# A change to a kernel

A Trainium2 kernel in raw Bass for eight cores. Each change is traced through the code before it is run; then its result is given, and at the end why.

## The inputs

From the reference program:

~~~python
D_MODEL = 1024
BATCH = 1
SEQ = 2048
DEPTH = 1
CHUNK = 64
N_MIXERS = 4
EXPAND = 2
D_INNER = EXPAND * D_MODEL
EPS = 1e-6
CONV_K = 31
FOX_HEAD_DIM = 128
FOX_HEADS = D_INNER // FOX_HEAD_DIM
QUERY_BLOCK = 128
GLA_HEADS = 4
GLA_KEY_DIM = D_INNER // 2
GLA_DK = GLA_KEY_DIM // GLA_HEADS
GLA_DV = D_INNER // GLA_HEADS
GLA_GATE_RANK = 16
GLA_GATE_NORM = 16.0
LRU_CONV_K = 4
LRU_BLOCKS = 16
LRU_BLOCK_W = D_INNER // LRU_BLOCKS
LRU_C = 8.0
kernel_name = "hybrid_interleaved_conv_fox_gla_rglru"
_drawn_inputs = setup_inputs
def setup_inputs(seed: int = 0) -> dict:
    key = jax.random.key(seed)
    ks = iter(jax.random.split(key, 40))
    f32 = jnp.float32
    def nrm(shape, scale):
        return jax.random.normal(next(ks), shape, f32) * scale
    def gain(shape):
        return 1.0 + nrm(shape, 0.01)
    n0, n1, n2, n3 = _count(0), _count(1), _count(2), _count(3)
    E, D = D_INNER, D_MODEL
    a0 = jax.random.uniform(next(ks), (n3, E), f32, 0.9, 0.999)
    s = a0 ** (1.0 / LRU_C)
    lam = jnp.log(s) - jnp.log1p(-s)
    return {
        "x": nrm((BATCH, SEQ, D), 1.0),
        "norm_g": gain((DEPTH, D)),
        "final_g": gain((D,)),
        "conv_w_in": nrm((n0, D, 3 * E), D ** -0.5),
        "conv_w_dw": nrm((n0, CONV_K, E), CONV_K ** -0.5),
        "conv_b_dw": nrm((n0, E), 0.02),
        "conv_ln_g": gain((n0, E)),
        "conv_ln_b": nrm((n0, E), 0.02),
        "conv_w_out": nrm((n0, E, D), E ** -0.5),
        "fox_w_in": nrm((n1, D, 4 * E + FOX_HEADS), D ** -0.5),
        "fox_b_f": 2.0 + nrm((n1, FOX_HEADS), 0.5),
        "fox_w_out": nrm((n1, E, D), E ** -0.5),
        "gla_w_in": nrm((n2, D, 2 * GLA_KEY_DIM + 2 * E), D ** -0.5),
        "gla_w_g1": nrm((n2, D, GLA_GATE_RANK), D ** -0.5),
        "gla_w_g2": nrm((n2, GLA_GATE_RANK, GLA_KEY_DIM), GLA_GATE_RANK ** -0.5),
        "gla_b_g": nrm((n2, GLA_KEY_DIM), 0.02),
        "gla_gn_g": gain((n2, GLA_DV)),
        "gla_w_out": nrm((n2, E, D), E ** -0.5),
        "lru_w_in": nrm((n3, D, 2 * E), D ** -0.5),
        "lru_w_conv": nrm((n3, LRU_CONV_K, E), LRU_CONV_K ** -0.5),
        "lru_b_conv": nrm((n3, E), 0.02),
        "lru_w_a": nrm((n3, LRU_BLOCKS, LRU_BLOCK_W, LRU_BLOCK_W), LRU_BLOCK_W ** -0.5),
        "lru_b_a": nrm((n3, E), 0.02),
        "lru_w_x": nrm((n3, LRU_BLOCKS, LRU_BLOCK_W, LRU_BLOCK_W), LRU_BLOCK_W ** -0.5),
        "lru_b_x": nrm((n3, E), 0.02),
        "lru_lam": lam,
        "lru_w_out": nrm((n3, E, D), E ** -0.5),
    }
def setup_inputs(seed=0):
    import zlib
    import numpy as np
    out = dict(_drawn_inputs(seed))
    spreads = {}
    factors = {'norm_g': 24.663,
     'final_g': 200.0,
     'conv_b_dw': 46.43,
     'conv_ln_g': 200.0,
     'conv_ln_b': 129.333}
    for name, (base, spread) in spreads.items():
        noise = np.random.default_rng([zlib.crc32(name.encode()), seed]).standard_normal(out[name].shape)
        drawn = base * np.exp(spread * noise) if base else spread * noise
        out[name] = __import__('jax').numpy.asarray(drawn.astype(out[name].dtype))
    for name, factor in factors.items():
        out[name] = (out[name] * factor).astype(out[name].dtype)
    return out
~~~

## The kernel

This version passes the check below.

~~~python
from contextlib import ExitStack
import concourse.bass as bass
from concourse import mybir
CORES = 8
P = 128
SEQ = 2048
D = 1024
E = 2048
TAPS = 31
EPS = 1e-6
BLOCKS = E // P
PAIRS = BLOCKS // 2
KD = D // P
TOK = SEQ // CORES
TILES = TOK // P
PAD = 32
T = PAD + TOK
FIRST = PAD - (TAPS - 1)
X_PIECES = 4
KX = KD // X_PIECES
XC = 96
X_COLS = T // XC
BANK = 512
PART_A, PART_B, PART_G = 0, 1, 2
GATES_AFTER_PAIR = (0, 1, 1, 1, 1, 1, 1, 1)
FULL_CHUNKS = (0,)
FULL_GATES = tuple(range(6, 16))
ACT_TAPS = 14
DVE_TAPS = TAPS - ACT_TAPS
ADDS = ACT_TAPS // 2
ACT_STEP, DVE_STEP = 3.3, 3.3
LOOK = 3
RAW, SPLIT, PROD, PACC, SQ, UBANKS = 6, 7, 4, 6, 4, 4
POOL_LO = tuple(range(SPLIT))
POOL_LO_FIRST = 3
SHIFT_PAIRS = 2
CENTER_PAIRS = 3
MERGE_AT = 8
Y_GROUPS = [(0, 1), (1, 2)] + [(c, c + 2) for c in range(2, BLOCKS, 2)]
LAST_K = 4
def chunk_order():
    order, gates = [], iter(range(BLOCKS))
    for p in range(PAIRS):
        for blk in (2 * p, 2 * p + 1):
            order += [(PART_B, blk), (PART_A, blk)]
        order += [(PART_G, next(gates)) for _ in range(GATES_AFTER_PAIR[p])]
    return order + [(PART_G, blk) for blk in gates]
ORDER = chunk_order()
N_IN = len(ORDER)
N_ALL = N_IN + BLOCKS
AT = {chunk: i for i, chunk in enumerate(ORDER)}
FULL = [i < N_IN and (i in FULL_CHUNKS or ORDER[i][0] == PART_G and ORDER[i][1] in FULL_GATES) for i in range(N_ALL)]
RAW_GATES = sum(GATES_AFTER_PAIR[:PAIRS - 1])
def nth_split(i):
    return i - sum(FULL[:i])
SPLIT_CHUNKS = [i for i in range(N_ALL) if not FULL[i]]
EARLY = SPLIT_CHUNKS[nth_split(N_IN) + SPLIT - 1] + 1
def lo_on_pool(i):
    return i >= N_IN and i - N_IN in POOL_LO
def nth_lo(i):
    return sum(lo_on_pool(j) == lo_on_pool(i) for j in SPLIT_CHUNKS if j < i)
TAP, MERGE, CENTER = "tap", "merge", "center"
def conv_order():
    order = []
    for p in range(PAIRS):
        for n in range(2 * DVE_TAPS):
            order.append((TAP, p, n // 2, n % 2))
            if p and n == MERGE_AT:
                order += [(MERGE, p - 1, 0, side) for side in range(2)]
            if p == CENTER_PAIRS and n > MERGE_AT and (n - MERGE_AT) % 3 == 0 and (n - MERGE_AT) // 3 <= CENTER_PAIRS:
                order.append((CENTER, (n - MERGE_AT) // 3 - 1, 0, 0))
    return order + [(MERGE, PAIRS - 1, 0, side) for side in range(2)]
CONV = conv_order()
CONV_AT = {step: n for n, step in enumerate(CONV)}
def paced(count, budget, ready, fixed, cost):
    done, until, left = 0, [], 0.0
    for step in range(N_IN):
        left = min(left, 0.0) + budget - fixed(step)
        while done < count and left > 0 and ready(done) <= step:
            done, left = done + 1, left - cost
        until.append(done)
    return until
def split_next(step):
    return not FULL[step + LOOK] and not lo_on_pool(step + LOOK)
ACT_UNTIL = paced(2 * ACT_TAPS * PAIRS, ACT_STEP, lambda n: AT[PART_A, 2 * (n // (2 * ACT_TAPS)) + 1] + 2,
                  lambda i: 0.95 * (not FULL[i + LOOK]) + 0.28 * (ORDER[i][0] != PART_A), 0.41)
def dve_ready(n):
    what, p, _, _ = CONV[n]
    if what == MERGE:
        return next((i + 2 for i in range(N_IN) if ACT_UNTIL[i] >= 2 * ACT_TAPS * (p + 1)), N_IN)
    return AT[PART_A, 2 * p + 1] + 1
DVE_UNTIL = paced(len(CONV), DVE_STEP, dve_ready,
                  lambda i: 1.14 * split_next(i) + 0.37 * (ORDER[i][0] == PART_A), 0.40)
def step_of(n):
    return next((i for i in range(N_IN) if DVE_UNTIL[i] > n), N_IN)
def centered_at(p):
    return CONV_AT[(CENTER, p, 0, 0) if p < CENTER_PAIRS else (MERGE, p, 0, 1)]
SHIFT_STEP = step_of(CONV_AT[MERGE, SHIFT_PAIRS - 1, 0, 1]) + 1
SQUARE_STEP = [max(step_of(centered_at(p)) + 1, step_of(centered_at(0)) + 1 + p) for p in range(PAIRS)]
SUM_STEP = [step + 1 for step in SQUARE_STEP]
assert SHIFT_STEP + 2 <= step_of(CONV_AT[TAP, CENTER_PAIRS, 0, 0]) < N_IN
def conv_block_kernel(nc, xT, x_rows, ident_in, vec_in, w_dw, final_g, w_in, w_out, out):
    f32, f32r = mybir.dt.float32, mybir.dt.float32r
    ALU, ACT = mybir.AluOpType, mybir.ActivationFunctionType
    ctx = ExitStack()
    with ctx:
        base = 16512
        used = [base]
        def place(name, cols, dtype, at=None):
            if at is None:
                at = used[0]
                used[0] = at + 4 * cols
            return nc.alloc_sbuf_tensor_at(name, [P, cols], dtype, offset=at)
        act_at = used[0]
        x_sb = place("x_sb", KD * T, f32)
        h = place("h", KD * T, f32)
        h_hi = place("h_hi", KD * T, f32r)
        h_lo = place("h_lo", KD * T, f32r)
        w_raw = place("w_raw", RAW * D, f32)
        w_hi = place("w_hi", SPLIT * D, f32r)
        w_lo = place("w_lo", SPLIT * D, f32r)
        v_at = used[0]
        v = place("v", BLOCKS * T, f32)
        sig = place("sig", 2 * T, f32)
        prod_at = used[0]
        prod = place("prod", PROD * 2 * TOK, f32)
        pacc = place("pacc", PACC * 2 * TOK, f32)
        c_at = used[0]
        conv = place("conv", BLOCKS * TOK, f32)
        gate = place("gate", BLOCKS * TOK, f32)
        ident = place("ident", P, f32)
        wdw = place("wdw", BLOCKS * TAPS, f32)
        vec = place("vec", 3 * BLOCKS + KD, f32)
        ones = place("ones", P, f32)
        ones_e = place("ones_e", P, f32)
        ones_s = place("ones_s", P, f32)
        shift = place("shift", TOK, f32)
        msq = place("msq", TOK, f32)
        diag = place("diag", X_COLS * XC, f32)
        stat = place("stat", 64, f32)
        assert used[0] <= 229344, used[0]
        x_sq = place("x_sq", KD * T, f32, c_at)
        x_sum = place("x_sum", T, f32, prod_at)
        y_hi = place("y_hi", BLOCKS * TOK, f32r, act_at)
        y_lo = place("y_lo", BLOCKS * TOK, f32r, act_at + 4 * BLOCKS * TOK)
        rows = place("rows", TILES * D, f32, v_at)
        fin_g = place("fin_g", D, f32, v_at + 4 * TILES * D)
        sq = place("sq", SQ * 2 * TOK, f32)
        var_bc = place("var_bc", TOK, f32)
        assert used[0] <= 229344, used[0]
        bdw, lng, lnb, nrm = vec[:, 0:16], vec[:, 16:32], vec[:, 32:48], vec[:, 48:56]
        half4, x_eps, x_r = stat[:, 0:4], stat[0:XC, 4:4 + X_COLS], stat[0:XC, 8:8 + X_COLS]
        v_var, v_eps, v_r = stat[:, 24:24 + TILES], stat[:, 12:12 + TILES], stat[:, 14:14 + TILES]
        row_ss, row_eps, row_r = stat[:, 16:20], stat[:, 20:22], stat[:, 22:24]
        u = [ctx.enter_context(nc.psum_tensor(f"u{n}", [P, BANK], f32)) for n in range(UBANKS)]
        acc = [ctx.enter_context(nc.psum_tensor(f"acc{n}", [P, BANK], f32)) for n in range(2)]
        bc_ps = ctx.enter_context(nc.psum_tensor("bc_ps", [P, BANK], f32))
        col_ps = ctx.enter_context(nc.psum_tensor("col_ps", [P, BANK], f32))
        def part(t, n, size):
            return t[:, n * size:(n + 1) * size]
        def hk(t, k, lo=FIRST):
            return t[:, k * T + lo:(k + 1) * T]
        def stationary(t, i, k):
            at = (nth_split(i) % SPLIT) * D + k * P
            return t[:, at:at + P]
        def tap(c, k):
            return v[:, c * T + FIRST + k:c * T + FIRST + k + TOK]
        def weight(c, k):
            return wdw[:, c * TAPS + k:c * TAPS + k + 1]
        def blocks_in(t, g):
            lo, hi = Y_GROUPS[g]
            return t[:, lo * TOK:hi * TOK]
        def blocks_of(t):
            return t.rearrange("p (c t) -> p c t", t=TOK)
        def over(ps, n):
            return ps.unsqueeze(1).broadcast_to([P, n, TOK])
        def sem(name):
            return ctx.enter_context(nc.semaphore(name))
        vec_in_sem, ident_loaded, wdw_in, fin_in = sem("vec_in"), sem("ident_in"), sem("wdw_in"), sem("fin_in")
        x_in = [sem(f"x_in{n}") for n in range(X_PIECES)]
        w_in_sem = [sem(f"w_in{n}") for n in range(RAW)]
        rows_in, rows_out = [sem(f"rows_in{n}") for n in range(TILES)], sem("rows_out")
        const_set, x_squared, x_added, x_col = sem("const_set"), sem("x_squared"), sem("x_added"), sem("x_col")
        x_eps_set, x_rstd, x_diag, x_bc = sem("x_eps_set"), sem("x_rstd"), sem("x_diag"), sem("x_bc")
        x_gained, h_set, h_hi_set, h_lo_set = sem("x_gained"), sem("h_set"), sem("h_hi_set"), sem("h_lo_set")
        hi_set, lo_set, lo_set_pool, mm_done = sem("hi_set"), sem("lo_set"), sem("lo_set_pool"), sem("mm_done")
        sig_ready, v_ready, gate_ready, raw_silu = sem("sig_ready"), sem("v_ready"), sem("gate_ready"), sem("raw_silu")
        prod_ready, pool_added, tap_done = sem("prod_ready"), sem("pool_added"), sem("tap_done")
        conv_done, shift_bc, shift_set, centered = sem("conv_done"), sem("shift_bc"), sem("shift_set"), sem("centered")
        squared, square_used, mean_sq = sem("squared"), sem("square_used"), sem("mean_sq")
        var_set, var_col = sem("var_set"), sem("var_col")
        v_eps_set, v_rstd, v_diag, v_bc = sem("v_eps_set"), sem("v_rstd"), sem("v_diag"), sem("v_bc")
        mean_off, scaled, swished, gated = sem("mean_off"), sem("scaled"), sem("swished"), sem("gated")
        y_hi_set, y_lo_set, out_done = sem("y_hi_set"), sem("y_lo_set"), sem("out_done")
        fin_scaled, summed, row_sq = sem("fin_scaled"), sem("summed"), sem("row_sq")
        row_eps_set, row_rstd, row_done = sem("row_eps_set"), sem("row_rstd"), sem("row_done")
        def wait_loaded(eng, i):
            eng.wait_ge(w_in_sem[i % RAW], 16 * (i // RAW + 1))
        def wait_lo(eng, i):
            eng.wait_ge(lo_set_pool if lo_on_pool(i) else lo_set, nth_lo(i) + 1)
        def wait_used(eng, i):
            eng.wait_ge(mm_done, i + 1)
        def wait_drained(eng, i):
            kind, blk = ORDER[i]
            eng.wait_ge({PART_A: v_ready, PART_B: sig_ready, PART_G: gate_ready}[kind], blk + 1)
        def free_split_slot(eng, i):
            n = nth_split(i)
            if n >= SPLIT:
                wait_used(eng, SPLIT_CHUNKS[n - SPLIT])
        def adds_through(p, j, side):
            return 2 * ADDS * p + 2 * (j - 1) + side + 1
        def taps_through(p, j, side):
            return 2 * DVE_TAPS * p + 2 * j + side + 1
        def wait_centered(eng, p):
            if p < CENTER_PAIRS:
                eng.wait_ge(centered, p + 1)
            else:
                eng.wait_ge(conv_done, 2 * p + 2)
        block = ctx.enter_context(nc.Block())
        @block.sync
        def _(sp):
            def load_w(i):
                if i >= RAW:
                    wait_used(sp, i - RAW) if FULL[i - RAW] else wait_lo(sp, i - RAW)
                if i < N_IN:
                    kind, blk = ORDER[i]
                    src = w_in[kind * BLOCKS + blk]
                else:
                    src = w_out[i - N_IN]
                sp.dma_start(part(w_raw, i % RAW, D), src).then_inc(w_in_sem[i % RAW], 16)
            sp.dma_start(vec[:, :], vec_in).then_inc(vec_in_sem, 16)
            for n in range(X_PIECES):
                sp.dma_start(part(x_sb, n, KX * T), xT[n]).then_inc(x_in[n], 16)
            load_w(0)
            sp.dma_start(ident[:, :], ident_in).then_inc(ident_loaded, 16)
            load_w(1)
            sp.dma_start(wdw[:, :], w_dw).then_inc(wdw_in, 16)
            for i in range(2, N_ALL - LAST_K):
                load_w(i)
            sp.wait_ge(conv_done, BLOCKS)
            sp.dma_start(fin_g[:, :], final_g.partition_broadcast(P)).then_inc(fin_in, 16)
            for t in range(TILES):
                sp.dma_start(part(rows, t, D), x_rows[t * P:(t + 1) * P, :]).then_inc(rows_in[t], 16)
            for i in range(N_ALL - LAST_K, N_ALL):
                load_w(i)
            for t in range(TILES):
                for b in range(2):
                    sp.wait_ge(row_done, 2 * t + b + 1)
                    sp.dma_start(out[t * P:(t + 1) * P, b * BANK:(b + 1) * BANK],
                                 part(rows, 2 * t + b, BANK)).then_inc(rows_out, 16)
            sp.wait_ge(rows_out, 2 * TILES * 16)
        @block.scalar
        def _(act):
            def make_hi(i):
                if FULL[i]:
                    return
                wait_loaded(act, i)
                free_split_slot(act, i)
                nc.scalar.activation(part(w_hi, nth_split(i) % SPLIT, D), part(w_raw, i % RAW, D), ACT.Copy)\
                  .then_inc(hi_set, 1)
            def drain(i):
                kind, blk = ORDER[i]
                if kind == PART_A:
                    return
                act.wait_ge(mm_done, i + 1)
                if kind == PART_B:
                    if blk >= 2:
                        act.wait_ge(v_ready, blk - 1)
                    nc.scalar.activation(part(sig, blk % 2, T)[:, FIRST:T], u[i % UBANKS][:, FIRST:T], ACT.Sigmoid)\
                      .then_inc(sig_ready, 1)
                else:
                    nc.scalar.activation(part(gate, blk, TOK), u[i % UBANKS][:, 0:TOK],
                                         ACT.Copy if blk < RAW_GATES else ACT.Silu).then_inc(gate_ready, 1)
            def products(lo, hi):
                for r in range(lo, hi):
                    p, n = r // (2 * ACT_TAPS), r % (2 * ACT_TAPS)
                    j, s, side = n // 4, n % 4 // 2, n % 2
                    c, k = 2 * p + s, 2 * j + side
                    if k == 0:
                        act.wait_ge(v_ready, c + 1)
                        if c >= PACC:
                            act.wait_ge(conv_done, c - PACC + 1)
                    if j == 0:
                        dst = part(pacc, c % PACC, 2 * TOK)
                    else:
                        fill = 2 * (ADDS - 1) * p + 2 * (j - 1) + s
                        if side == 0 and fill >= PROD:
                            p0, n0 = (fill - PROD) // (2 * (ADDS - 1)), (fill - PROD) % (2 * (ADDS - 1))
                            act.wait_ge(pool_added, adds_through(p0, n0 // 2 + 1, n0 % 2))
                        dst = part(prod, fill % PROD, 2 * TOK)
                    dst = dst[:, side * TOK:(side + 1) * TOK]
                    if k == 0:
                        nc.scalar.activation(dst, tap(c, k), ACT.Identity, scale=weight(c, k), bias=bdw[:, c:c + 1])\
                          .then_inc(prod_ready, 1)
                    else:
                        nc.scalar.activation(dst, tap(c, k), ACT.Copy, scale=weight(c, k)).then_inc(prod_ready, 1)
            def square(p):
                wait_centered(act, p)
                if p >= SQ:
                    act.wait_ge(square_used, p - SQ + 1)
                nc.scalar.activation(part(sq, p % SQ, 2 * TOK), part(conv, p, 2 * TOK), ACT.Square).then_inc(squared, 1)
            for n in range(X_PIECES):
                act.wait_ge(x_in[n], 16)
                nc.scalar.activation(part(x_sq, n, KX * T), part(x_sb, n, KX * T), ACT.Square).then_inc(x_squared, 1)
            for i in range(LOOK - 1):
                make_hi(i)
            for n in range(X_PIECES):
                act.wait_ge(h_set, n + 1)
                nc.scalar.activation(part(h_hi, n, KX * T), part(h, n, KX * T), ACT.Copy).then_inc(h_hi_set, 1)
            make_hi(LOOK - 1)
            act.wait_ge(wdw_in, 16)
            for i in range(N_IN):
                if i:
                    drain(i - 1)
                make_hi(i + LOOK)
                products(ACT_UNTIL[i - 1] if i else 0, ACT_UNTIL[i])
                if i == SHIFT_STEP + 1:
                    act.wait_ge(shift_bc, 1)
                    nc.scalar.activation(shift[:, :], bc_ps[:, 0:TOK], ACT.Copy).then_inc(shift_set, 1)
                for p in range(PAIRS):
                    if SQUARE_STEP[p] == i:
                        square(p)
            drain(N_IN - 1)
            products(ACT_UNTIL[N_IN - 1], 2 * ACT_TAPS * PAIRS)
            for p in range(PAIRS - 1):
                if SQUARE_STEP[p] >= N_IN:
                    square(p)
            for i in range(N_IN + LOOK, EARLY):
                make_hi(i)
            act.wait_ge(gate_ready, RAW_GATES)
            nc.scalar.activation(gate[:, 0:RAW_GATES * TOK], gate[:, 0:RAW_GATES * TOK], ACT.Silu).then_inc(raw_silu, 1)
            square(PAIRS - 1)
            act.wait_ge(square_used, PAIRS)
            nc.scalar.activation(msq[:, :], bc_ps[:, 0:TOK], ACT.Square).then_inc(mean_sq, 1)
            def swish(g):
                act.wait_ge(scaled, g + 1)
                for c in range(*Y_GROUPS[g]):
                    nc.scalar.activation(part(conv, c, TOK), part(conv, c, TOK), ACT.Silu,
                                         scale=lng[:, c:c + 1], bias=lnb[:, c:c + 1]).then_inc(swished, 1)
            def split_y(g):
                act.wait_ge(gated, g + 1)
                if g == 0:
                    wait_used(act, N_IN - 1)
                nc.scalar.activation(blocks_in(y_hi, g), blocks_in(conv, g), ACT.Copy).then_inc(y_hi_set, 1)
            swish(0)
            for g in range(len(Y_GROUPS)):
                if g + 1 < len(Y_GROUPS):
                    swish(g + 1)
                split_y(g)
                if g >= 2 and EARLY + g - 2 < N_ALL:
                    make_hi(EARLY + g - 2)
            for i in range(EARLY + len(Y_GROUPS) - 2, N_ALL):
                make_hi(i)
            for t in range(TILES):
                for b in range(2):
                    act.wait_ge(summed, 2 * t + b + 1)
                    nc.scalar.activation(u[2 * t + b][:, :], part(rows, 2 * t + b, BANK), ACT.Square,
                                         accum_out=row_ss[:, 2 * t + b:2 * t + b + 1]).then_inc(row_sq, 1)
        @block.vector
        def _(dve):
            def make_lo(i):
                if FULL[i] or lo_on_pool(i):
                    return
                dve.wait_ge(hi_set, nth_split(i) + 1)
                slot = nth_split(i) % SPLIT
                nc.vector.tensor_tensor(part(w_lo, slot, D), part(w_raw, i % RAW, D),
                                        part(w_hi, slot, D).bitcast(f32), ALU.subtract).then_inc(lo_set, 1)
            def glu(i):
                kind, blk = ORDER[i]
                if kind != PART_A:
                    return
                dve.wait_ge(mm_done, i + 1)
                dve.wait_ge(sig_ready, blk + 1)
                nc.vector.tensor_tensor(part(v, blk, T)[:, FIRST:T], u[i % UBANKS][:, FIRST:T],
                                        part(sig, blk % 2, T)[:, FIRST:T], ALU.mult).then_inc(v_ready, 1)
            def conv_steps(lo, hi):
                for what, p, j, side in CONV[lo:hi]:
                    c = 2 * p + side
                    if what == TAP:
                        conv_tap(p, j, side, c)
                    elif what == MERGE:
                        dve.wait_ge(pool_added, adds_through(p, ADDS, side))
                        dve.wait_ge(tap_done, taps_through(p, DVE_TAPS - 1, side))
                        nc.vector.tensor_tensor(part(conv, c, TOK), part(conv, c, TOK),
                                                part(pacc, c % PACC, 2 * TOK)[:, 0:TOK], ALU.add).then_inc(conv_done, 1)
                    else:
                        dve.wait_ge(shift_set, 1)
                        dve.wait_ge(conv_done, 2 * p + 2)
                        piece = blocks_of(part(conv, p, 2 * TOK))
                        nc.vector.tensor_tensor(piece, piece, over(shift[:, :], 2), ALU.subtract).then_inc(centered, 1)
            def conv_tap(p, j, side, c):
                a, k = acc[side][:, 0:TOK], ACT_TAPS + j
                if j:
                    dve.wait_ge(tap_done, taps_through(p, j - 1, side))
                else:
                    dve.wait_ge(v_ready, c + 1)
                    if p:
                        dve.wait_ge(tap_done, taps_through(p - 1, DVE_TAPS - 1, side))
                if j == 0 and p < CENTER_PAIRS:
                    nc.vector.tensor_scalar(a, tap(c, k), weight(c, k), None, op0=ALU.mult).then_inc(tap_done, 1)
                elif j == 0:
                    dve.wait_ge(shift_set, 1)
                    nc.vector.scalar_tensor_tensor(out=a, in0=tap(c, k), scalar=weight(c, k), in1=shift[:, :],
                                                   op0=ALU.mult, op1=ALU.subtract).then_inc(tap_done, 1)
                else:
                    nc.vector.scalar_tensor_tensor(out=a if j < DVE_TAPS - 1 else part(conv, c, TOK), in0=tap(c, k),
                                                   scalar=weight(c, k), in1=a, op0=ALU.mult, op1=ALU.add)\
                      .then_inc(tap_done, 1)
            nc.vector.memset(half4, -0.5).then_inc(const_set, 1)
            nc.vector.memset(ones[:, :], 1.0).then_inc(const_set, 1)
            nc.vector.memset(ones_e[:, :], 1.0 / E).then_inc(const_set, 1)
            nc.vector.memset(ones_s[:, :], 1.0 / (2 * P * SHIFT_PAIRS)).then_inc(const_set, 1)
            for n in range(1, X_PIECES):
                dve.wait_ge(x_squared, n + 1)
                if n > 1:
                    dve.wait_ge(x_added, n - 1)
                nc.vector.tensor_tensor(part(x_sq, 0, KX * T), part(x_sq, 0, KX * T), part(x_sq, n, KX * T), ALU.add)\
                  .then_inc(x_added, 1)
            dve.wait_ge(x_added, X_PIECES - 1)
            nc.vector.tensor_tensor(x_sum[:, :], x_sq[:, 0:T], x_sq[:, T:2 * T], ALU.add).then_inc(x_added, 1)
            dve.wait_ge(x_col, 1)
            nc.vector.tensor_scalar(x_eps, col_ps[0:XC, 0:X_COLS], 1.0 / D, EPS, op0=ALU.mult, op1=ALU.add)\
              .then_inc(x_eps_set, 1)
            dve.wait_ge(ident_loaded, 16)
            dve.wait_ge(x_rstd, 1)
            for n in range(X_COLS):
                nc.vector.tensor_scalar(diag[0:XC, n * XC:(n + 1) * XC], ident[0:XC, 0:XC], x_r[:, n:n + 1], None,
                                        op0=ALU.mult).then_inc(x_diag, 1)
            make_lo(0)
            make_lo(1)
            dve.wait_ge(x_bc, 1)
            for n in range(X_PIECES + 1):
                if n < X_PIECES:
                    dve.wait_ge(x_gained, KX * (n + 1))
                    piece = part(h, n, KX * T).rearrange("p (k t) -> p k t", t=T)
                    nc.vector.tensor_tensor(piece, piece, bc_ps[:, 0:T].unsqueeze(1).broadcast_to([P, KX, T]), ALU.mult)\
                      .then_inc(h_set, 1)
                if n:
                    dve.wait_ge(h_hi_set, n)
                    nc.vector.tensor_tensor(part(h_lo, n - 1, KX * T), part(h, n - 1, KX * T),
                                            part(h_hi, n - 1, KX * T).bitcast(f32), ALU.subtract).then_inc(h_lo_set, 1)
            for i in range(2, LOOK):
                make_lo(i)
            dve.wait_ge(wdw_in, 16)
            for i in range(N_IN):
                if i:
                    glu(i - 1)
                make_lo(i + LOOK)
                conv_steps(DVE_UNTIL[i - 1] if i else 0, DVE_UNTIL[i])
            conv_steps(DVE_UNTIL[N_IN - 1], len(CONV))
            dve.wait_ge(mean_sq, 1)
            nc.vector.tensor_tensor(var_bc[:, :], col_ps[:, 0:TOK], msq[:, :], ALU.subtract).then_inc(var_set, 1)
            dve.wait_ge(var_set, 1)
            for t in range(TILES):
                nc.vector.scalar_tensor_tensor(out=diag[:, t * P:(t + 1) * P], in0=var_bc[:, t * P:(t + 1) * P], scalar=1.0,
                                               in1=ident[:, :], op0=ALU.mult, op1=ALU.mult,
                                               accum_out=v_var[:, t:t + 1]).then_inc(var_col, 1)
            dve.wait_ge(var_col, TILES)
            nc.vector.tensor_scalar(v_eps, v_var, EPS, None, op0=ALU.add).then_inc(v_eps_set, 1)
            dve.wait_ge(v_rstd, 1)
            for t in range(TILES):
                nc.vector.tensor_scalar(diag[:, t * P:(t + 1) * P], ident[:, :], v_r[:, t:t + 1], None, op0=ALU.mult)\
                  .then_inc(v_diag, 1)
            def take_mean_off(g):
                piece, n = blocks_of(blocks_in(conv, g)), Y_GROUPS[g][1] - Y_GROUPS[g][0]
                nc.vector.tensor_tensor(piece, piece, over(bc_ps[:, 0:TOK], n), ALU.subtract).then_inc(mean_off, 1)
            def scale(g):
                piece, n = blocks_of(blocks_in(conv, g)), Y_GROUPS[g][1] - Y_GROUPS[g][0]
                dve.wait_ge(mean_off, g + 1)
                nc.vector.tensor_tensor(piece, piece, over(col_ps[:, 0:TOK], n), ALU.mult).then_inc(scaled, 1)
            def apply_gate(g):
                hi = Y_GROUPS[g][1]
                dve.wait_ge(swished, hi)
                dve.wait_ge(raw_silu, 1)
                dve.wait_ge(gate_ready, max(hi, RAW_GATES))
                nc.vector.tensor_tensor(blocks_in(conv, g), blocks_in(conv, g), blocks_in(gate, g), ALU.mult)\
                  .then_inc(gated, 1)
            def split_y(g):
                dve.wait_ge(y_hi_set, g + 1)
                nc.vector.tensor_tensor(blocks_in(y_lo, g), blocks_in(conv, g), blocks_in(y_hi, g).bitcast(f32),
                                        ALU.subtract).then_inc(y_lo_set, 1)
            for g in range(4):
                take_mean_off(g)
            dve.wait_ge(v_bc, 1)
            scale(0)
            scale(1)
            for g in range(len(Y_GROUPS)):
                apply_gate(g)
                if g + 2 < len(Y_GROUPS):
                    if g + 4 < len(Y_GROUPS):
                        take_mean_off(g + 4)
                    scale(g + 2)
                split_y(g)
                if g >= 2 and EARLY + g - 2 < N_ALL:
                    make_lo(EARLY + g - 2)
            for i in range(EARLY + len(Y_GROUPS) - 2, N_ALL):
                make_lo(i)
            dve.wait_ge(fin_in, 16)
            nc.vector.tensor_scalar(fin_g[:, :], fin_g[:, :], float(D) ** 0.5, None, op0=ALU.mult).then_inc(fin_scaled, 1)
            for t in range(TILES):
                dve.wait_ge(rows_in[t], 16)
                for b in range(2):
                    dve.wait_ge(out_done, 2 * t + b + 1)
                    nc.vector.tensor_tensor(part(rows, 2 * t + b, BANK), u[2 * t + b][:, :], part(rows, 2 * t + b, BANK),
                                            ALU.add).then_inc(summed, 1)
                dve.wait_ge(row_sq, 2 * t + 2)
                nc.vector.tensor_scalar(row_eps[:, t:t + 1], row_ss[:, 2 * t:2 * t + 1], row_ss[:, 2 * t + 1:2 * t + 2],
                                        float(D) * EPS, op0=ALU.add, op1=ALU.add).then_inc(row_eps_set, 1)
                dve.wait_ge(row_rstd, t + 1)
                dve.wait_ge(fin_scaled, 1)
                for b in range(2):
                    half = part(rows, 2 * t + b, BANK)
                    nc.vector.scalar_tensor_tensor(out=half, in0=half, scalar=row_r[:, t:t + 1],
                                                   in1=part(fin_g, b, BANK), op0=ALU.mult, op1=ALU.mult)\
                      .then_inc(row_done, 1)
        @block.gpsimd
        def _(pool):
            pool.wait_ge(vec_in_sem, 16)
            for k in range(KD):
                if k % KX == 0:
                    pool.wait_ge(x_in[k // KX], 16)
                nc.gpsimd.tensor_scalar(part(h, k, T), part(x_sb, k, T), nrm[:, k:k + 1], 1.0,
                                        op0=ALU.mult, op1=ALU.mult).then_inc(x_gained, 1)
            pool.wait_ge(const_set, 1)
            pool.wait_ge(x_eps_set, 1)
            nc.gpsimd.tensor_tensor(x_r, x_eps, half4[0:XC, 0:X_COLS], ALU.pow).then_inc(x_rstd, 1)
            for p in range(PAIRS):
                for j in range(1, ADDS):
                    for side in range(2):
                        total = part(pacc, (2 * p + side) % PACC, 2 * TOK)
                        pool.wait_ge(prod_ready, 2 * ACT_TAPS * p + 4 * j + 2 * side + 2)
                        if j > 1:
                            pool.wait_ge(pool_added, adds_through(p, j - 1, side))
                        fill = 2 * (ADDS - 1) * p + 2 * (j - 1) + side
                        nc.gpsimd.tensor_tensor(total, total, part(prod, fill % PROD, 2 * TOK), ALU.add)\
                          .then_inc(pool_added, 1)
                for side in range(2):
                    total = part(pacc, (2 * p + side) % PACC, 2 * TOK)
                    pool.wait_ge(pool_added, adds_through(p, ADDS - 1, side))
                    nc.gpsimd.tensor_tensor(total[:, 0:TOK], total[:, 0:TOK], total[:, TOK:2 * TOK], ALU.add)\
                      .then_inc(pool_added, 1)
            def make_lo(i):
                slot = nth_split(i) % SPLIT
                pool.wait_ge(hi_set, nth_split(i) + 1)
                nc.gpsimd.tensor_tensor(part(w_lo, slot, D), part(w_raw, i % RAW, D),
                                        part(w_hi, slot, D).bitcast(f32), ALU.subtract).then_inc(lo_set_pool, 1)
            for k in POOL_LO[:POOL_LO_FIRST]:
                make_lo(N_IN + k)
            pool.wait_ge(v_eps_set, 1)
            nc.gpsimd.tensor_tensor(v_r, v_eps, half4[:, 0:TILES], ALU.pow).then_inc(v_rstd, 1)
            for k in POOL_LO[POOL_LO_FIRST:]:
                make_lo(N_IN + k)
            for t in range(TILES):
                pool.wait_ge(row_eps_set, t + 1)
                nc.gpsimd.tensor_tensor(row_r[:, t:t + 1], row_eps[:, t:t + 1], half4[:, 0:1], ALU.pow).then_inc(row_rstd, 1)
        @block.tensor
        def _(pe):
            pe.wait_ge(const_set, 4)
            pe.wait_ge(x_added, X_PIECES)
            for n in range(X_COLS):
                last = nc.tensor.matmul(col_ps[0:XC, n:n + 1], x_sum[:, n * XC:(n + 1) * XC], ones[:, 0:1],
                                        start=True, stop=True)
            last.then_inc(x_col, 1)
            pe.wait_ge(x_diag, X_COLS)
            for n in range(X_COLS):
                last = nc.tensor.matmul(bc_ps[:, n * XC:(n + 1) * XC], ones[0:XC, :], diag[0:XC, n * XC:(n + 1) * XC],
                                        start=True, stop=True)
            last.then_inc(x_bc, 1)
            def project(i):
                lo = PAD if ORDER[i][0] == PART_G else FIRST
                to = u[i % UBANKS][:, 0:TOK] if lo == PAD else u[i % UBANKS][:, FIRST:T]
                if i >= UBANKS:
                    wait_drained(pe, i - UBANKS)
                if FULL[i]:
                    wait_loaded(pe, i)
                    for k in range(KD):
                        if i == 0 and k % KX == 0:
                            pe.wait_ge(h_set, k // KX + 1)
                        at = (i % RAW) * D + k * P
                        last = nc.tensor.matmul(to, w_raw[:, at:at + P], hk(h, k, lo), start=k == 0, stop=k == KD - 1)
                else:
                    wait_lo(pe, i)
                    for k in range(KD):
                        if i == SPLIT_CHUNKS[0] and k % KX == 0:
                            pe.wait_ge(h_lo_set, k // KX + 1)
                        for n, (w, hp) in enumerate(((w_hi, h_hi), (w_hi, h_lo), (w_lo, h_hi))):
                            last = nc.tensor.matmul(to, stationary(w, i, k), hk(hp, k, lo),
                                                    start=k == 0 and n == 0, stop=k == KD - 1 and n == 2)
                last.then_inc(mm_done, 1)
            def sum_for_shift():
                for c in range(2 * SHIFT_PAIRS):
                    pe.wait_ge(conv_done, c + 1)
                    last = nc.tensor.matmul(bc_ps[:, 0:TOK], ones_s[:, :], part(conv, c, TOK),
                                            start=c == 0, stop=c == 2 * SHIFT_PAIRS - 1)
                last.then_inc(shift_bc, 1)
            def add_sums(p):
                wait_centered(pe, p)
                if p == 0:
                    pe.wait_ge(shift_set, 1)
                for side in range(2):
                    nc.tensor.matmul(bc_ps[:, 0:TOK], ones_e[:, :], part(conv, 2 * p + side, TOK),
                                     start=p == 0 and side == 0, stop=p == PAIRS - 1 and side == 1)
                pe.wait_ge(squared, p + 1)
                for side in range(2):
                    last = nc.tensor.matmul(col_ps[:, 0:TOK], ones_e[:, :], part(sq, 2 * (p % SQ) + side, TOK),
                                            start=p == 0 and side == 0, stop=p == PAIRS - 1 and side == 1)
                last.then_inc(square_used, 1)
            for i in range(N_IN):
                project(i)
                if i == SHIFT_STEP:
                    sum_for_shift()
                for p in range(PAIRS):
                    if SUM_STEP[p] == i:
                        add_sums(p)
            for p in range(PAIRS):
                if SUM_STEP[p] >= N_IN:
                    add_sums(p)
            pe.wait_ge(v_diag, TILES)
            for t in range(TILES):
                last = nc.tensor.matmul(col_ps[:, t * P:(t + 1) * P], ones[:, :], diag[:, t * P:(t + 1) * P],
                                        start=True, stop=True)
            last.then_inc(v_bc, 1)
            def wait_y(k):
                pe.wait_ge(y_lo_set, next(g for g, (lo, hi) in enumerate(Y_GROUPS) if k < hi) + 1)
            def out_step(k, t, b, last_k):
                i = N_IN + k
                for n, (yp, w) in enumerate(((y_hi, w_hi), (y_lo, w_hi), (y_hi, w_lo))):
                    at = (nth_split(i) % SPLIT) * D + b * BANK
                    last = nc.tensor.matmul(u[2 * t + b][:, :], yp[:, k * TOK + t * P:k * TOK + (t + 1) * P],
                                            w[:, at:at + BANK], start=k == 0 and n == 0, stop=last_k and n == 2)
                return last
            for i in range(N_IN - UBANKS, N_IN):
                wait_drained(pe, i)
            for k in range(BLOCKS - LAST_K):
                wait_lo(pe, N_IN + k)
                wait_y(k)
                for t in range(TILES):
                    for b in range(2):
                        last = out_step(k, t, b, False)
                last.then_inc(mm_done, 1)
            for t in range(TILES):
                for b in range(2):
                    for k in range(BLOCKS - LAST_K, BLOCKS):
                        if t == 0 and b == 0:
                            wait_lo(pe, N_IN + k)
                            wait_y(k)
                        last = out_step(k, t, b, k == BLOCKS - 1)
                    last.then_inc(out_done, 1)
def kernel(**inputs):
    import numpy as np
    import concourse.bacc as bacc
    from concourse import mybir as mb
    from concourse.bass_utils import run_bass_kernel_spmd
    def arr(name):
        return np.asarray(inputs[name])
    def by_partition(a):
        return np.ascontiguousarray(a.reshape(-1, P).T)
    x = arr("x")
    tokens = x.reshape(SEQ, D)
    padded = np.concatenate([np.zeros((PAD, D), tokens.dtype), tokens])
    shared = {
        "ident": np.eye(P, dtype=np.float32),
        "vec": np.ascontiguousarray(np.concatenate(
            [by_partition(arr("conv_b_dw")[0]), by_partition(arr("conv_ln_g")[0]),
             by_partition(arr("conv_ln_b")[0]), by_partition(arr("norm_g")[0])], axis=1)),
        "w_dw": np.ascontiguousarray(
            arr("conv_w_dw")[0].reshape(TAPS, BLOCKS, P).transpose(2, 1, 0).reshape(P, BLOCKS * TAPS)),
        "final_g": np.ascontiguousarray(arr("final_g")),
        "w_in": np.ascontiguousarray(
            arr("conv_w_in")[0].reshape(KD, P, 3 * BLOCKS, P).transpose(2, 1, 0, 3).reshape(3 * BLOCKS, P, KD * P)),
        "w_out": np.ascontiguousarray(arr("conv_w_out")[0].reshape(BLOCKS, P, D)),
    }
    in_maps = []
    for core in range(CORES):
        mine = padded[core * TOK:core * TOK + T]
        in_maps.append({
            "xT": np.ascontiguousarray(
                mine.reshape(T, X_PIECES, KX, P).transpose(1, 3, 2, 0).reshape(X_PIECES, P, KX * T)),
            "x_rows": np.ascontiguousarray(tokens[core * TOK:(core + 1) * TOK]), **shared})
    nc = bacc.Bacc("TRN2", target_bir_lowering=False, num_devices=1)
    names = ("xT", "x_rows", "ident", "vec", "w_dw", "final_g", "w_in", "w_out")
    args = [nc.dram_tensor(f"{n}_dram", in_maps[0][n].shape, mb.dt.from_np(in_maps[0][n].dtype),
                           kind="ExternalInput").ap() for n in names]
    out = nc.dram_tensor("out_dram", (TOK, D), mb.dt.float32, kind="ExternalOutput").ap()
    conv_block_kernel(nc, *args, out)
    r = run_bass_kernel_spmd(nc, [{f"{n}_dram": m[n] for n in names} for m in in_maps], core_ids=list(range(CORES)))
    return np.concatenate([r.results[core]["out_dram"] for core in range(CORES)]).reshape(x.shape)
~~~

## The check

Each version is built for the chip and then run in the instruction-level simulator with its race detector on. The run must end, and the outputs must be finite and agree with the reference within bounds. A version can fail by a data race, a semaphore race, a deadlock, NaN or inf, wrong values, a read of memory that it has not written, or a refusal by the build. The simulator fills memory that was never written with NaN and refuses most reads of bytes that still belong to an earlier tile.

## Change 1, to the kernel above

~~~diff
--- before.py
+++ after.py
@@ -134,7 +134,6 @@
         ones = place("ones", P, f32)
         ones_e = place("ones_e", P, f32)
         ones_s = place("ones_s", P, f32)
-        shift = place("shift", TOK, f32)
         msq = place("msq", TOK, f32)
         diag = place("diag", X_COLS * XC, f32)
         stat = place("stat", 64, f32)
@@ -156,6 +155,7 @@
         acc = [ctx.enter_context(nc.psum_tensor(f"acc{n}", [P, BANK], f32)) for n in range(2)]
         bc_ps = ctx.enter_context(nc.psum_tensor("bc_ps", [P, BANK], f32))
         col_ps = ctx.enter_context(nc.psum_tensor("col_ps", [P, BANK], f32))
+        shift, mean_bc, sq_bc = col_ps[:, 0:TOK], bc_ps[:, 0:TOK], bc_ps[:, TOK:2 * TOK]
         def part(t, n, size):
             return t[:, n * size:(n + 1) * size]
         def hk(t, k, lo=FIRST):
@@ -316,7 +316,7 @@
                 products(ACT_UNTIL[i - 1] if i else 0, ACT_UNTIL[i])
                 if i == SHIFT_STEP + 1:
                     act.wait_ge(shift_bc, 1)
-                    nc.scalar.activation(shift[:, :], bc_ps[:, 0:TOK], ACT.Copy).then_inc(shift_set, 1)
+                    nc.scalar.activation(shift, bc_ps[:, 0:TOK], ACT.Copy).then_inc(shift_set, 1)
                 for p in range(PAIRS):
                     if SQUARE_STEP[p] == i:
                         square(p)
@@ -332,6 +332,11 @@
             square(PAIRS - 1)
             act.wait_ge(square_used, PAIRS)
             nc.scalar.activation(msq[:, :], bc_ps[:, 0:TOK], ACT.Square).then_inc(mean_sq, 1)
+            act.wait_ge(var_col, TILES)
+            act.wait_ge(v_rstd, 1)
+            for t in range(TILES):
+                nc.scalar.activation(diag[:, t * P:(t + 1) * P], ident[:, :], ACT.Copy, scale=v_r[:, t:t + 1])\
+                  .then_inc(v_diag, 1)
             def swish(g):
                 act.wait_ge(scaled, g + 1)
                 for c in range(*Y_GROUPS[g]):
@@ -381,29 +386,31 @@
                     elif what == MERGE:
                         dve.wait_ge(pool_added, adds_through(p, ADDS, side))
                         dve.wait_ge(tap_done, taps_through(p, DVE_TAPS - 1, side))
-                        nc.vector.tensor_tensor(part(conv, c, TOK), part(conv, c, TOK),
+                        nc.vector.tensor_tensor(part(conv, c, TOK), dve_sum(p, side),
                                                 part(pacc, c % PACC, 2 * TOK)[:, 0:TOK], ALU.add).then_inc(conv_done, 1)
                     else:
                         dve.wait_ge(shift_set, 1)
                         dve.wait_ge(conv_done, 2 * p + 2)
                         piece = blocks_of(part(conv, p, 2 * TOK))
-                        nc.vector.tensor_tensor(piece, piece, over(shift[:, :], 2), ALU.subtract).then_inc(centered, 1)
+                        nc.vector.tensor_tensor(piece, piece, over(shift, 2), ALU.subtract).then_inc(centered, 1)
+            def dve_sum(p, side):
+                return part(acc[side], p % 2, TOK)
             def conv_tap(p, j, side, c):
-                a, k = acc[side][:, 0:TOK], ACT_TAPS + j
+                a, k = dve_sum(p, side), ACT_TAPS + j
                 if j:
                     dve.wait_ge(tap_done, taps_through(p, j - 1, side))
                 else:
                     dve.wait_ge(v_ready, c + 1)
-                    if p:
-                        dve.wait_ge(tap_done, taps_through(p - 1, DVE_TAPS - 1, side))
+                    if p > 1:
+                        dve.wait_ge(conv_done, 2 * (p - 2) + side + 1)
                 if j == 0 and p < CENTER_PAIRS:
                     nc.vector.tensor_scalar(a, tap(c, k), weight(c, k), None, op0=ALU.mult).then_inc(tap_done, 1)
                 elif j == 0:
                     dve.wait_ge(shift_set, 1)
-                    nc.vector.scalar_tensor_tensor(out=a, in0=tap(c, k), scalar=weight(c, k), in1=shift[:, :],
+                    nc.vector.scalar_tensor_tensor(out=a, in0=tap(c, k), scalar=weight(c, k), in1=shift,
                                                    op0=ALU.mult, op1=ALU.subtract).then_inc(tap_done, 1)
                 else:
-                    nc.vector.scalar_tensor_tensor(out=a if j < DVE_TAPS - 1 else part(conv, c, TOK), in0=tap(c, k),
+                    nc.vector.scalar_tensor_tensor(out=a, in0=tap(c, k),
                                                    scalar=weight(c, k), in1=a, op0=ALU.mult, op1=ALU.add)\
                       .then_inc(tap_done, 1)
             nc.vector.memset(half4, -0.5).then_inc(const_set, 1)
@@ -449,7 +456,7 @@
                 conv_steps(DVE_UNTIL[i - 1] if i else 0, DVE_UNTIL[i])
             conv_steps(DVE_UNTIL[N_IN - 1], len(CONV))
             dve.wait_ge(mean_sq, 1)
-            nc.vector.tensor_tensor(var_bc[:, :], col_ps[:, 0:TOK], msq[:, :], ALU.subtract).then_inc(var_set, 1)
+            nc.vector.tensor_tensor(var_bc[:, :], sq_bc, msq[:, :], ALU.subtract).then_inc(var_set, 1)
             dve.wait_ge(var_set, 1)
             for t in range(TILES):
                 nc.vector.scalar_tensor_tensor(out=diag[:, t * P:(t + 1) * P], in0=var_bc[:, t * P:(t + 1) * P], scalar=1.0,
@@ -457,10 +464,6 @@
                                                accum_out=v_var[:, t:t + 1]).then_inc(var_col, 1)
             dve.wait_ge(var_col, TILES)
             nc.vector.tensor_scalar(v_eps, v_var, EPS, None, op0=ALU.add).then_inc(v_eps_set, 1)
-            dve.wait_ge(v_rstd, 1)
-            for t in range(TILES):
-                nc.vector.tensor_scalar(diag[:, t * P:(t + 1) * P], ident[:, :], v_r[:, t:t + 1], None, op0=ALU.mult)\
-                  .then_inc(v_diag, 1)
             def take_mean_off(g):
                 piece, n = blocks_of(blocks_in(conv, g)), Y_GROUPS[g][1] - Y_GROUPS[g][0]
                 nc.vector.tensor_tensor(piece, piece, over(bc_ps[:, 0:TOK], n), ALU.subtract).then_inc(mean_off, 1)
@@ -598,12 +601,12 @@
                 if p == 0:
                     pe.wait_ge(shift_set, 1)
                 for side in range(2):
-                    nc.tensor.matmul(bc_ps[:, 0:TOK], ones_e[:, :], part(conv, 2 * p + side, TOK),
-                                     start=p == 0 and side == 0, stop=p == PAIRS - 1 and side == 1)
+                    nc.tensor.matmul(mean_bc, ones_e[:, :], part(conv, 2 * p + side, TOK),
+                                     start=p == 0 and side == 0, stop=p == PAIRS - 1 and side == 1, skip_group_check=True)
                 pe.wait_ge(squared, p + 1)
                 for side in range(2):
-                    last = nc.tensor.matmul(col_ps[:, 0:TOK], ones_e[:, :], part(sq, 2 * (p % SQ) + side, TOK),
-                                            start=p == 0 and side == 0, stop=p == PAIRS - 1 and side == 1)
+                    last = nc.tensor.matmul(sq_bc, ones_e[:, :], part(sq, 2 * (p % SQ) + side, TOK),
+                                            start=False, stop=p == PAIRS - 1 and side == 1, skip_group_check=True)
                 last.then_inc(square_used, 1)
             for i in range(N_IN):
                 project(i)
~~~

### Trace

1. The diff, hunk by hunk.
 - The SBUF tensor `shift` (256 fp32) goes; later placements move down 1024 bytes.
 - `shift` becomes `col_ps[:, 0:256]`; `mean_bc`, `sq_bc` become columns 0:256 and 256:512 of bank `bc_ps`.
 - ACT copies the shift from `bc_ps` to `col_ps`.
 - ACT gains waits on `var_col`, `v_rstd` and two writes of `diag` with `v_diag` increments.
 - DVE: MERGE reads `dve_sum(p, side)` instead of `conv`; the sum alternates between halves of `acc[side]` by `p % 2`; the first tap waits on `conv_done` of pair p-2 instead of `tap_done` of pair p-1; the last tap stays in PSUM.
 - DVE reads `sq_bc` for the variance and loses the `v_rstd` wait and the diag loop.
 - PE sums squares in `sq_bc` with `start=False`; both sums get `skip_group_check=True`.

2. Operand legality. Does any DVE instruction take two PSUM tensors, of which the Trainium skill (PSUM) says the second reads as zeros?
 - CENTER: `piece` is SBUF, `shift` PSUM.
 - First tap for p >= 3: `tap` SBUF, scalar SBUF, `shift` PSUM, output `acc` PSUM.
 - Later taps: `tap` SBUF, `a` PSUM.
 - MERGE: `dve_sum` PSUM, `pacc` SBUF, output `conv`.
 - Variance: `sq_bc` PSUM, `msq` SBUF.
 Each has one PSUM input. GpSimd never names `shift`, `acc` or the banks. ACT's PSUM-to-PSUM copy is fp32. `over(shift, 2)` unsqueezes a sliced AP, the form already used on `bc_ps[:, 0:TOK]`.

3. `col_ps` as the home of the shift. Earlier uses: PE writes columns 0:3 (`x_col`), DVE reads them (`x_eps_set`), long before. ACT writes after `act.wait_ge(shift_bc, 1)`, which follows `conv_done` 1 to 4 on PE, and those follow the `x_eps` read in DVE's chain through `x_rstd`. Does anything overwrite the shift before its last use? `add_sums` formerly wrote `col_ps`; it now writes `sq_bc` in the other bank. The next writer is the `v_bc` matmul loop behind `v_diag` >= 2.
 DVE's last reader is pair 7, j=0. Its result goes through `tap_done`, MERGE, `conv_done` = 16, the squares, `square_used` = 8, `mean_sq`, `var_col`, and only then ACT's `v_diag`. CENTER reads are covered by `centered`, awaited by ACT and PE. Reads before the write are barred by `dve.wait_ge(shift_set, 1)` in both reader branches. No two engines meet in this bank.

4. `bc_ps` carrying two sums. PE order for p=0: mean side 0 `start=True`, mean side 1 `start=False`, square sides 0 and 1 `start=False`. Could stale bits in columns 256:512 make the first square accumulate onto old data? The earlier broadcast wrote columns 192:288 (n=2), so 256:288 had bits set. The Trainium skill (PSUM) states that `first_mm` clears the bits of the whole 2 KiB bank over the written quadrants. All 128 output partitions are written, so mean side 0 at p=0 clears columns 256:512 too. Square side 0 overwrites, side 1 adds.
 For p=1 to 7 neither sum has a start, so nothing clears again: 16 matmuls accumulate in each half. `sum_for_shift` also starts in this bank, but at `SHIFT_STEP`; `add_sums(0)` waits for `shift_set`, which follows it. Pairs run in ascending p since both terms of `SQUARE_STEP` grow with p. Matmuls complete in program order on TensorE, so the clear precedes the overwrite. The idiom is the skill's "first_mm on the first matmul only", in disjoint columns.

5. Bank conflicts in `bc_ps`. ACT's shift copy reads while PE could next write; `pe.wait_ge(shift_set, 1)` at p=0 precedes the first mean matmul. At the end ACT reads columns 0:256 after `square_used` >= 8, incremented by the last square matmul, behind which all mean matmuls are complete. DVE reads `sq_bc` after `mean_sq`, so the ACT read is over. `take_mean_off` then reads the same bank on DVE alone; ACT's new instructions touch SBUF only, PE writes `col_ps`. Closed.

6. Alternating halves of `acc`. Pair 0 uses columns 0:256, pair 1 256:512, pair 2 0:256 again.
 - p=0, 1: j=0 writes an unused half, before any read.
 - p=2, side 0: waits `conv_done` >= 1, which is MERGE of pair 0 side 0; side 1 waits >= 2. MERGE (0, sides 0 and 1) is emitted in pair 1 after n=8, so it is queued earlier.
 - p=7: sides wait for 11 and 12, the merges of pair 5, emitted during pair 6.
 No wait refers to a later DVE instruction, so no cycle. Is the write after the merge's read ordered? Yes, by that increment. The half is still live at MERGE: pair p+1 writes the other half.

7. The dropped `tap_done` wait. For p=1, side 0, j=0 no longer waits for the end of pair 0. Can a later wait be met early? For pair 0, j=16 the counts are 33 and 34; pair 1, j=0 gives 35 and 36; j=1 side 0 waits for 35. All increments come from the strict FIFO VectorE queue, so the 35th is the intended one. Adjacent sides were always in flight together, and this adds the same kind of overlap only. MERGE of pair 0 waits for 33 and 34.

8. `conv` is now first written by MERGE, not by the last tap. It aliases `x_sq`, whose reads ended before `h` existed. Readers wait on `conv_done` or `centered`, as needed. MERGE no longer reads `conv`, so no unwritten bytes are read. Shift arithmetic is intact: CENTER subtracts for pairs 0 to 2, the first tap for pairs 3 to 7.

9. ACT building `diag`. DVE writes `diag` as the product output of the variance step; ACT waits `var_col` >= 2, so writes are ordered. `v_r` comes from GpSimd through `v_rstd`. `ident` was awaited by DVE before its `var_col` increments, so ACT inherits that order. `ACT.Copy` with a `[P, 1]` scale appears in `products`. PE reads after `v_diag` >= 2.
 Deadlock? ACT's wait needs DVE's variance, which needs only ACT's earlier `mean_sq`. GpSimd's `v_rstd` is preceded by lo chunks `N_IN`+0 to +2, whose hi parts ACT makes in its main loop with `LOOK` = 3. `swish(0)`, now behind these waits, needs `scaled` and hence `v_bc` anyway.

10. DVE without `v_rstd`. `take_mean_off(0..3)` starts sooner and rewrites `conv`. All ACT and PE reads of `conv` precede `square_used` = 8, hence `mean_sq`, already awaited. `scale(0)` still waits `v_bc`. It does not use `v_r` any more. Closed.

11. Weighing. The riskiest access is the square sum with `start=False` in a bank formerly written; it is closed by the whole-bank clear of `start=p == 0 and side == 0` on `mean_bc` immediately before it. The shift's residence in `col_ps` is closed by moving the square sum out. No fault was found; a small doubt remains over how the simulator treats a group without a start under `skip_group_check`, which the Trainium skill does not say. The forecast is a pass.

Verdict before the run: it passes the check (chance of passing: 90 in 100).

### Result

The version passed the check. It also gave the right result on a Trainium2 chip.

## Why change 1 passed

A near version failed with a data race:

~~~text
PsumBankConflict: PSUM bank conflict (core 0): DVE READ(bc_ps) and the earlier PE WRITE(bc_ps) both use PSUM bank 6, partitions 0-31, and nothing orders them: the earlier instruction is PE instruction #716 and engine DVE is only synchronized with PE instructions through #666.
Prior Instruction I-2946 :  PE Matmult out=[dt.float32@bc_ps_set:[[512, 128], [1, 256]]] in=[dt.float32@conv_60_set+256:[[4096, 128], [1, 256]], dt.float32@ones_e_66_set:[[128, 128], [1, 128]]] start_tensor_calc=False stop_tensor_calc=False tile_size=(128, 128) tile_position=(0, 0) 
[cut]
~~~

From that version to this one:

~~~diff
--- before.py
+++ after.py
@@ -156,5 +156,5 @@
         bc_ps = ctx.enter_context(nc.psum_tensor("bc_ps", [P, BANK], f32))
         col_ps = ctx.enter_context(nc.psum_tensor("col_ps", [P, BANK], f32))
-        shift = bc_ps[:, TOK:2 * TOK]
+        shift, mean_bc, sq_bc = col_ps[:, 0:TOK], bc_ps[:, 0:TOK], bc_ps[:, TOK:2 * TOK]
         def part(t, n, size):
             return t[:, n * size:(n + 1) * size]
@@ -457,5 +457,5 @@
             conv_steps(DVE_UNTIL[N_IN - 1], len(CONV))
             dve.wait_ge(mean_sq, 1)
-            nc.vector.tensor_tensor(var_bc[:, :], col_ps[:, 0:TOK], msq[:, :], ALU.subtract).then_inc(var_set, 1)
+            nc.vector.tensor_tensor(var_bc[:, :], sq_bc, msq[:, :], ALU.subtract).then_inc(var_set, 1)
             dve.wait_ge(var_set, 1)
             for t in range(TILES):
@@ -602,10 +602,10 @@
                     pe.wait_ge(shift_set, 1)
                 for side in range(2):
-                    nc.tensor.matmul(bc_ps[:, 0:TOK], ones_e[:, :], part(conv, 2 * p + side, TOK),
-                                     start=p == 0 and side == 0, stop=p == PAIRS - 1 and side == 1)
+                    nc.tensor.matmul(mean_bc, ones_e[:, :], part(conv, 2 * p + side, TOK),
+                                     start=p == 0 and side == 0, stop=p == PAIRS - 1 and side == 1, skip_group_check=True)
                 pe.wait_ge(squared, p + 1)
                 for side in range(2):
-                    last = nc.tensor.matmul(col_ps[:, 0:TOK], ones_e[:, :], part(sq, 2 * (p % SQ) + side, TOK),
-                                            start=p == 0 and side == 0, stop=p == PAIRS - 1 and side == 1)
+                    last = nc.tensor.matmul(sq_bc, ones_e[:, :], part(sq, 2 * (p % SQ) + side, TOK),
+                                            start=False, stop=p == PAIRS - 1 and side == 1, skip_group_check=True)
                 last.then_inc(square_used, 1)
             for i in range(N_IN):
~~~

The easiest place to break is where the shift lives in PSUM. DVE reads it until pair 7's first tap, while PE is already accumulating sums for earlier pairs.

The near version had `shift = bc_ps[:, TOK:2 * TOK]`, and PE summed means in `bc_ps[:, 0:TOK]`. Its message names a PE write of columns 0:256 with input `conv_60_set+256`. That is block 1, so pair 0, side 1 of `add_sums`, against a DVE read of `bc_ps`. The reads for `h` come long before this write and those of `take_mean_off` come after `mean_sq`, so the read is one of `shift`: a CENTER of pair 1 or 2 (PE waited for pair 0's), or a first tap of pairs 4 to 7 with `in1=shift`. The columns are disjoint, but the bank is shared. The rule, from the message and the Trainium skill's PSUM page, is that two engines must be ordered per bank and quadrant, not per address.

Here `shift` is `col_ps[:, 0:TOK]`. PE's next write to that bank is the `v_bc` loop behind `pe.wait_ge(v_diag, TILES)`, which follows every shift read. The squares moved to `sq_bc`, in the bank `bc_ps`, where after `shift_set` PE alone works until ACT has waited for `square_used` to reach `PAIRS`.

Sharing `bc_ps` between the two sums is sound because `start=p == 0 and side == 0` on `mean_bc` clears the whole bank's bits (skill page). The squares then use `start=False`, so they overwrite once and add afterwards.

The trace in hindsight. The forecast was right. Step 3 decided it: no PE write reaches `col_ps` between the shift copy and its last DVE read; step 5 closes the other bank, step 4 the accumulation bits.

Step 8 is false in "whose reads ended before `h` existed": Pool writes `h` after only `vec_in_sem` and `x_in`, with no wait on the squares. What holds is that the `x_sq` reads end before `h_set`, through `x_added`, `x_col`, `x_eps_set`, `x_rstd`, `x_diag` and `x_bc`, long before MERGE writes `conv`.

Step 4's stale bits in columns 256:288 are gone before `add_sums(0)`: the `start=c == 0` of `sum_for_shift` has already cleared the whole bank, and its matmuls set bits in columns 0:256 only. The clear on `mean_bc` is still needed for columns 0:256, so the step's conclusion stands.

The pass settles step 11's doubt about a group without a start under `skip_group_check`. The correct chip result agrees with the whole-bank clear.

To carry over. When an operand moves from SBUF into PSUM, list every other engine's access to that whole bank during its lifetime, disjoint columns included. When two sums are open at once in one bank and quadrant, check that none of their matmuls but the first issued clears it.
